# A change to a kernel

A Trainium2 kernel in raw Bass for eight cores. Each change is traced through the code before it is run; then its result is given, and at the end why.

## The inputs

From the reference program:

~~~python
D_MODEL = 2048
BATCH = 8
SEQ = 4096
DEPTH = 1
DEC_BATCH = 16
DEC_SEQ = 2048
MIX_WIDTH = D_MODEL
HEAD_DIM = 128
ATTN_WIDTH = MIX_WIDTH // 2
N_HEADS = ATTN_WIDTH // HEAD_DIM
N_KV = 2
GROUP = N_HEADS // N_KV
KV_WIDTH = N_KV * HEAD_DIM
WINDOW = 128
BLOCK = 128
ROPE_THETA = 10000.0
GMLP_WIDTH = MIX_WIDTH - ATTN_WIDTH
GMLP_HEAD_DIM = 128
N_GMLP_HEADS = GMLP_WIDTH // GMLP_HEAD_DIM
CHUNK = 128
PLE_DIM = 256
EPS = 1e-6
IN_SPLITS = (
    ATTN_WIDTH,
    ATTN_WIDTH + KV_WIDTH,
    ATTN_WIDTH + 2 * KV_WIDTH,
    2 * ATTN_WIDTH + 2 * KV_WIDTH,
    2 * ATTN_WIDTH + 2 * KV_WIDTH + GMLP_WIDTH,
    2 * ATTN_WIDTH + 2 * KV_WIDTH + 2 * GMLP_WIDTH,
)
IN_WIDTH = 2 * ATTN_WIDTH + 2 * KV_WIDTH + 3 * GMLP_WIDTH
def setup_inputs(seed: int = 0) -> dict:
    key = jax.random.key(seed)
    ks = jax.random.split(key, 16)
    f = jnp.float32
    nrm = jax.random.normal
    return {
        "x_prompt": nrm(ks[0], (BATCH, SEQ, D_MODEL), f),
        "x_sample": nrm(ks[1], (DEC_BATCH, DEC_SEQ, D_MODEL), f),
        "p_prompt": nrm(ks[2], (DEPTH, BATCH, SEQ, PLE_DIM), f),
        "p_sample": nrm(ks[3], (DEPTH, DEC_BATCH, DEC_SEQ, PLE_DIM), f),
        "pre_norm_g": 1.0 + 0.05 * nrm(ks[4], (DEPTH, D_MODEL), f),
        "w_in": nrm(ks[5], (DEPTH, D_MODEL, IN_WIDTH), f) * D_MODEL ** -0.5,
        "attn_sink": 0.5 * nrm(ks[6], (DEPTH, N_HEADS), f),
        "gmlp_ln_g": 1.0 + 0.05 * nrm(ks[7], (DEPTH, GMLP_WIDTH), f),
        "gmlp_ln_b": 0.02 * nrm(ks[8], (DEPTH, GMLP_WIDTH), f),
        "gmlp_ws": nrm(ks[9], (DEPTH, N_GMLP_HEADS, CHUNK, CHUNK), f) * CHUNK ** -0.5,
        "gmlp_bs": 1.0 + 0.05 * nrm(ks[10], (DEPTH, N_GMLP_HEADS, CHUNK), f),
        "w_out": nrm(ks[11], (DEPTH, MIX_WIDTH, D_MODEL), f) * MIX_WIDTH ** -0.5,
        "post_norm_g": 1.0 + 0.05 * nrm(ks[12], (DEPTH, D_MODEL), f),
        "w_pe": nrm(ks[13], (DEPTH, PLE_DIM, D_MODEL), f) * PLE_DIM ** -0.5,
        "w_pg": nrm(ks[14], (DEPTH, D_MODEL, D_MODEL), f) * D_MODEL ** -0.5,
    }
~~~

## The kernel

This version passes the check below. Parts that the changes do not touch are left out, as marked.

~~~python
import math
from contextlib import ExitStack
import numpy as np
import concourse.bass as bass
import concourse.mybir as mybir
from concourse.bass_utils import run_bass_kernel_spmd
F32 = mybir.dt.float32
BF16 = mybir.dt.bfloat16
AF = mybir.ActivationFunctionType
ALU = mybir.AluOpType
AX = mybir.AxisListType
D = 2048
INW = 5632
NB = 4
# ... lines 15 to 21 stand in the diff
        self.passed = {}
    def wait_ge(self, sem, value):
        if value > self.passed.get(sem.name, 0):
            self.passed[sem.name] = value
            self.eng.wait_ge(sem, value)
def build(seqs, rows_a, rows_b):
    nc = bass.Bass("TRN2", target_bir_lowering=False)
    def din(name, shape):
        return nc.dram_tensor(name, shape, F32, kind="ExternalInput").ap()
    xin = {"a": din("xa", [rows_a, D]), "b": din("xb", [rows_b, D])}
    pin = {"a": din("pa", [rows_a, 256]), "b": din("pb", [rows_b, 256])}
    yout = {"a": nc.dram_tensor("ya", [rows_a, D], F32, kind="ExternalOutput").ap(),
            "b": nc.dram_tensor("yb", [rows_b, D], F32, kind="ExternalOutput").ap()}
# ... lines 35 to 38 left out
    pre_g = din("pre_g", [1, D])
# ... lines 40 to 46 left out
    win_s = nc.dram_tensor("win_s", [11, 128, 8192], BF16).ap()
    wout_s = nc.dram_tensor("wout_s", [4, 128, 8192], BF16).ap()
    wpg_s = nc.dram_tensor("wpg_s", [4, 128, 8192], BF16).ap()
    wpe_s = nc.dram_tensor("wpe_s", [4, 128, 1024], BF16).ap()
    with ExitStack() as st:
        st.enter_context(nc.allow_non_contiguous_dma(reason="tiny per-partition parameter loads"))
        def sb(name, shape, dt):
            return st.enter_context(nc.sbuf_tensor("sb_" + name, shape, dt))
        def sem(name):
            return st.enter_context(nc.semaphore(name))
        RBt = sb("RB", [128, 12288], BF16)
        hT = RBt[:, :].rearrange("p (k t) -> p k t", k=16)
        hb = sb("hb", [128, 2, 2048], BF16)
# ... lines 60 to 66 stand in the diff
        amT = XHt[:, :].bitcast(BF16).rearrange("p (k t) -> p k t", k=16)
        ys = sb("ys", [128, 4, 2048], F32)
        QTt = sb("QT", [128, 4096], BF16)
        qT = QTt[:, :].rearrange("p (h t) -> p h t", h=8)
# ... lines 71 to 78 stand in the diff
        x1T = GUt[:, :].rearrange("p (k t) -> p k t", k=16)
        NNt = sb("NN", [128, 4096], BF16)
# ... lines 81 to 87 stand in the diff
        ropeA = sb("ropeA", [128, 512], F32)
        ropeB = sb("ropeB", [128, 512], F32)
# ... lines 90 to 95 stand in the diff
        ident = sb("ident", [128, 128], BF16)
        ones = sb("ones", [128, 128], BF16)
        maskP = sb("maskP", [128, 128], BF16)
        maskN = sb("maskN", [128, 128], BF16)
        mf = sb("mf", [128, 128], F32)
# ... lines 101 to 115 stand in the diff
        C_SSQX, C_RX = 0, 6
        C_GSUM, C_GSSQ, C_GMEAN, C_GMSQ, C_GR = 12, 20, 24, 28, 32
        C_YSSQ, C_YT, C_YR = 36, 52, 56
        def col(c):
            return stt[:, c:c + 1]
        w_in_v = w_in.rearrange("(kc p) n -> p kc n", p=128)
        w_out_v = w_out.rearrange("(kc p) n -> p kc n", p=128)
        w_pg_v = w_pg.rearrange("(kc p) n -> p kc n", p=128)
        w_pe_v = w_pe.rearrange("(kc p) n -> p kc n", p=128)
        bank_full = [sem("bank_full%d" % i) for i in range(8)]
        bank_taken = [sem("bank_taken%d" % i) for i in range(8)]
        setup_in = sem("setup_in")
# ... lines 128 to 138 stand in the diff
        xr_in = [sem("xr_in%d" % i) for i in range(4)]
        cs_in = sem("cs_in")
# ... lines 141 to 145 left out
        x_rms = sem("x_rms")
        hb_done = sem("hb_done")
# ... lines 148 to 160 left out
        x1b_done = sem("x1b_done")
# ... lines 162 to 170 left out
        NT = len(tiles)
        KV0, ROPE0, MASK0 = [0], [0], [0]
# ... lines 173 to 181 left out
        def rope_slot(t, r):
            T = tiles[t]
            return r if r < T["nkv"] else T["hl"] + (r - T["nkv"]) % NB
        def rope_before(t, r):
            half = rope_slot(t, r) % 2
            n = ROPE0[t] + r - 1
            while n >= 0:
                u = max(i for i in range(NT) if ROPE0[i] <= n)
                if rope_slot(u, n - ROPE0[u]) % 2 == half:
# ... lines 191 to 193 left out
        def h_block(n):
            u = max(i for i in range(NT) if KV0[i] <= n)
            return u, n - KV0[u]
        def h_slots(t):
            done = {g: [] for g in range(17)}
            begun = {g: [] for g in range(17)}
            if t + 1 < NT:
                left, pend = list(range(tiles[t + 1]["nkv"])), []
                for g in range(0, 16, 2):
                    if len(pend) >= 2:
                        done[g].append(pend.pop(0))
                    if left:
                        begun[g].append(left.pop(0))
                        pend.append(begun[g][-1])
                done[16] = pend
                assert not left
            return done, begun
# ... lines 211 to 245 stand in the diff
            bank, use = PS[key]
            g.wait_ge(bank_full[bank], use + 1)
            return bank
# ... lines 249 to 251 left out
        PIECES = ["kv", "q0", "q1", "vg0", "vg1", "ga0", "ga1", "u0", "u1", "gg0", "gg1",
                  "w0", "w1", "w2", "w3", "pg0", "pg1", "pg2", "pg3"]
        NP = len(PIECES)
        def last_key(n):
            t, pi = divmod(n, NP)
            name = PIECES[pi]
            if name == "kv":
                return ("kv", t, tiles[t]["nkv"] - 1)
            if name[0] == "q":
                return ("q", t, int(name[1]), 3)
            if name[:2] == "vg":
                return ("vg", t, int(name[2]), 3)
            if name[0] == "w":
                return ("w", t, int(name[1]), 3)
            if name[:2] == "pg":
                return ("pga", t, int(name[2]), 3)
            return (name[:-1], t, 4 * int(name[-1]) + 3)
        @block.tensor
        def _(eng):
            g = Gate(eng)
            def take(key):
# ... lines 273 to 275 left out
                g.wait_ge(bank_taken[bank], use)
# ... lines 277 to 288 stand in the diff
                    ins = eng.transpose(out=psb[out_bank][:, c * 128:(c + 1) * 128], in_=src(c), identity=ident[:, :])
                ins.then_inc(bank_full[out_bank], 1)
            def h_transposes(t, s):
                i = (KV0[t] + s) % 2
                for half in range(2):
                    k = take(("h", t, s, half))
                    g.wait_ge(hb_done, KV0[t] + s + 1)
                    transposes(None, lambda c: hb[:, i, (half * 8 + c) * 128:(half * 8 + c + 1) * 128], 8, k)
# ... lines 297 to 301 left out
            def mm_tok(t, key, ws, slot):
# ... lines 303 to 305 left out
                for kc in range(16):
                    ins = eng.matmul(psum[k][:, :], lhsT=hT[:, kc, slot * 128:(slot + 1) * 128],
                                     rhs=wr[:, ws, kc * 512:(kc + 1) * 512], start=(kc == 0), stop=(kc == 15))
                ins.then_inc(bank_full[k], 1)
            def mm_feat(t, key, ws, cg):
                k = take(key)
                c0 = tiles[t]["hl"] * 128
                for kc in range(16):
                    ins = eng.matmul(psum[k][:, :], lhsT=wr[:, ws, kc * 512 + cg * 128:kc * 512 + (cg + 1) * 128],
                                     rhs=hT[:, kc, c0:c0 + 512], start=(kc == 0), stop=(kc == 15))
                ins.then_inc(bank_full[k], 1)
            def att_qk(t, ui):
                T = tiles[t]
                n, gr = ui % NB, ui // NB
# ... lines 320 to 329 left out
            def att_pv(t, ui):
                T = tiles[t]
                gr = ui // NB
                own, js = near(T, ui)
                k_o = take(("o", t, ui))
                g.wait_ge(masked, masks_up_to(t, ui))
# ... lines 336 to 359 left out
            for t, T in enumerate(tiles):
# ... lines 361 to 401 left out
                for i in range(4):
                    ws = weights(t, 11 + i)
                    for b in range(NB):
# ... lines 405 to 407 left out
                        for fc in range(16):
                            ins = eng.matmul(psum[k][:, :], lhsT=amT[:, fc, b * 128:(b + 1) * 128],
                                             rhs=wr[:, ws, fc * 512:(fc + 1) * 512], start=(fc == 0), stop=(fc == 15))
# ... lines 411 to 418 left out
                for b in range(NB):
# ... lines 420 to 426 stand in the diff
                    m = 4 * t + i
                    for b in range(NB):
                        k_a, k_b = take(("pga", t, i, b)), take(("pgb", t, i, b))
                        taken(g, ("x", t, b, 0))
                        taken(g, ("x", t, b, 1))
                        for kc in range(16):
# ... lines 433 to 439 stand in the diff
                                             rhs=wpe[:, m % 2, c * 512:(c + 1) * 512], start=(c == 0), stop=(c == 1))
# ... lines 441 to 446 left out
        def _(eng):
# ... lines 448 to 472 stand in the diff
                g.wait_ge(xh_in[i], 16 * (n // 2 + 1))
                if n >= 2:
                    filled(g, ("h", *h_block(n - 2), 1))
                if t > 0:
                    g.wait_ge(x1_done, 4 * t)
                eng.activation(out=hb[:, i, :], in_=xh[:, i, :], func=AF.Square,
# ... lines 479 to 486 stand in the diff
                if t > 0:
                    g.wait_ge(x1_done, 4 * t)
                out_of(key, eng.copy(out=hT[:, 0:8, s * 128:(s + 1) * 128],
                                     in_=psb[k][:, :].rearrange("p (c t) -> p c t", c=8)))
            def rope_out(t, r):
                T = tiles[t]
                key = ("rt", t, r)
                k = filled(g, key)
                if r < T["nkv"]:
                    nh, dst = 2, kT[:, :, r * 128:(r + 1) * 128]
                else:
                    gr, b = divmod(r - T["nkv"], 4)
                    nh, dst = 4, qT[:, 4 * gr:4 * gr + 4, b * 128:(b + 1) * 128]
                out_of(key, eng.copy(out=dst, in_=psb[k][:, 0:nh * 128].rearrange("p (h t) -> p h t", h=nh)))
            def exps(t, ui):
                T = tiles[t]
                own, js = near(T, ui)
# ... lines 504 to 510 stand in the diff
                    out_of(key, eng.activation(out=PT[:, ui % 2, jj, :], in_=psum[k][:, :], func=AF.Exp, scale=SCALE))
            g.wait_ge(setup_in, 16 * N_SETUP)
            eng.activation(out=esink[:, :], in_=esink[:, :], func=AF.Exp).then_inc(act_setup, 1)
            k = filled(g, "wsT")
            out_of("wsT", eng.copy(out=wsT[:, :, :].rearrange("p h q -> p (h q)"), in_=psb[k][:, :]))
# ... lines 516 to 539 stand in the diff
                        out_of(key, eng.activation(out=gv[:, b, half * 512:(half + 1) * 512], in_=psum[k][:, :],
                                                   func=AF.Gelu, accum_out=col(C_GSUM + 2 * b + half)))
                        if half == 0 and b == 0:
                            rope_out(t, nkv + 7)
                        if half == 1:
                            taken(g, ("vg", t, 0, b))
                            taken(g, ("vg", t, 1, b))
                            eng.activation(out=junk[:, :], in_=gv[:, b, :], func=AF.Square,
                                           accum_out=col(C_GSSQ + b)).then_inc(gv_ssq, 1)
# ... lines 549 to 551 left out
                hooks = {"ga0": [0, 1], "ga1": [2, 3], "u0": [4, 5], "u1": [6, 7], "gg0": [], "gg1": []}
# ... lines 553 to 560 stand in the diff
                        h = 4 * int(name[-1]) + cg
                        key = (name[:-1], t, h)
                        k = filled(g, key)
                        if name[:-1] == "ga":
                            out_of(key, eng.activation(out=gaT[:, h, :], in_=psum[k][:, :], func=AF.Silu))
                        elif name[:-1] == "u":
                            out_of(key, eng.activation(out=uT[:, h, :], in_=psum[k][:, :], func=AF.Gelu))
                        else:
                            n = 8 * t + h
                            if n >= 2:
                                g.wait_ge(gg_done, n - 1)
# ... lines 572 to 581 stand in the diff
                        if t > 0:
                            g.wait_ge(out_done[b], 16 * t)
                        k = filled(g, key)
                        eng.copy(out=ys[:, b, i * 512:(i + 1) * 512], in_=psum[k][:, :])
# ... lines 586 to 588 left out
                        out_of(key, eng.activation(out=junk[:, js * 512:(js + 1) * 512], in_=psum[k][:, :],
                                                   func=AF.Square, accum_out=col(C_YSSQ + 4 * b + i)))
                key = ("p", t)
                k = filled(g, key)
                filled(g, ("qk", t, 7, len(near(T, 7)[1]) - 1))
                out_of(key, eng.copy(out=pT.rearrange("p c t -> p (c t)"), in_=psb[k][:, :]))
# ... lines 595 to 597 left out
                def cast(b):
# ... lines 599 to 607 stand in the diff
                    if b + 1 < NB:
                        cast(b + 1)
                    for half in range(2):
                        key = ("x", t, b, half)
                        k = filled(g, key)
                        out_of(key, eng.copy(out=x1T[:, half * 8:half * 8 + 8, b * 128:(b + 1) * 128],
                                             in_=psb[k][:, :].rearrange("p (c t) -> p c t", c=8)))
                done, begun = h_slots(t)
                filled(g, ("sp", t, 3, 1))
                for i in range(4):
                    for b in range(NB):
                        n = 4 * i + b
                        key = ("pga", t, i, b)
                        k = filled(g, key)
                        if n >= 2:
                            taken(g, ("pgb", t, (n - 2) // 4, (n - 2) % 4))
# ... lines 624 to 631 left out
        def _(eng):
# ... lines 633 to 636 left out
            def step(ins):
                ins.then_inc(dve_step, 1)
# ... lines 639 to 663 stand in the diff
                eng.tensor_scalar(out=col(C_RX + s), in0=col(C_SSQX + s), scalar1=1.0 / D, scalar2=EPS,
# ... lines 665 to 670 stand in the diff
                out_of(key, eng.tensor_copy(out=hT[:, 8:16, s * 128:(s + 1) * 128],
                                            in_=psb[k][:, :].rearrange("p (c t) -> p c t", c=8)))
            def rope(t, r, key, nh, release):
                slot = rope_slot(t, r)
                w = nh * 128
                k = filled(g, key)
# ... lines 677 to 683 left out
                eng.tensor_tensor(out=av, in0=psv, in1=cosb.unsqueeze(1).unsqueeze(1).to_broadcast([128, nh, 2, 64]),
                                  op=ALU.mult)
                eng.tensor_tensor(out=bv[:, :, 0, :], in0=psv[:, :, 1, :],
                                  in1=sinb.unsqueeze(1).to_broadcast([128, nh, 64]), op=ALU.mult)
                ins = eng.tensor_tensor(out=bv[:, :, 1, :], in0=psv[:, :, 0, :],
                                        in1=sinb.unsqueeze(1).to_broadcast([128, nh, 64]), op=ALU.mult)
# ... lines 690 to 692 left out
            def att_out(t, ui):
                gr, n = ui // NB, ui % NB
                rs = ui % 2
# ... lines 696 to 703 left out
                key = ("o", t, ui)
                k_o = filled(g, key)
                after_step()
                out_of(key, eng.tensor_tensor(out=tmpA[:, rs, :], in0=psum[k_o][:, :], in1=Rr[:, rs, :], op=ALU.mult))
                taken(g, key)
                for h in range(4):
                    taken(g, ("ga", t, 4 * gr + h))
                eng.tensor_tensor(out=amT[:, 4 * gr:4 * gr + 4, n * 128:(n + 1) * 128],
                                  in0=tmpA[:, rs, :].rearrange("p (h q) -> p h q", h=4),
                                  in1=gaT[:, 4 * gr:4 * gr + 4, n * 128:(n + 1) * 128], op=ALU.mult).then_inc(am_att, 1)
            g.wait_ge(setup_in, 16 * N_SETUP)
            eng.tensor_copy(out=wsb, in_=wsf).then_inc(dve_setup, 1)
            for half in range(2):
                key = ("wsum", half)
                k = filled(g, key)
                for h4 in range(4):
                    h = 4 * half + h4
                    ins = eng.scalar_tensor_tensor(out=Bias[:, h, :], in0=psum[k][:, h4 * 128:(h4 + 1) * 128],
                                                   scalar=lnb[:, h:h + 1], in1=bs_bc[:, h * 128:(h + 1) * 128],
                                                   op0=ALU.mult, op1=ALU.add)
                out_of(key, ins)
            g.wait_ge(act_setup, 1)
# ... lines 726 to 750 stand in the diff
                gr_ = stt[:, C_GR:C_GR + 4]
# ... lines 752 to 755 left out
                step(eng.tensor_scalar(out=mean, in0=mean, scalar1=1.0 / 1024, scalar2=None, op0=ALU.mult))
                after_step()
                step(eng.tensor_tensor(out=msq, in0=mean, in1=mean, op=ALU.mult))
                after_step()
                step(eng.scalar_tensor_tensor(out=gr_, in0=gssq, scalar=1.0 / 1024, in1=msq, op0=ALU.mult, op1=ALU.subtract))
# ... lines 761 to 765 left out
                for b in range(NB):
                    eng.tensor_scalar(out=nn[:, b, :], in0=gv[:, b, :], scalar1=stt[:, C_GMEAN + b:C_GMEAN + b + 1],
                                      scalar2=stt[:, C_GR + b:C_GR + b + 1],
                                      op0=ALU.subtract, op1=ALU.mult).then_inc(nn_done, 1)
                hooks = {"ga0": [], "ga1": [0, 1], "u0": [2, 3], "u1": [4, 5], "gg0": [6, 7], "gg1": []}
# ... lines 771 to 778 stand in the diff
                        if name[:-1] == "gg":
# ... lines 780 to 782 left out
                            eng.tensor_tensor(out=uT[:, h, :], in0=uT[:, h, :], in1=sg[:, cg % 2, :],
                                              op=ALU.mult).then_inc(gg_done, 1)
                for b in range(NB):
                    for hq in range(2):
                        key = ("sp", t, b, hq)
                        rs = hq
                        k = filled(g, key)
                        for h in range(4):
                            hh = 4 * hq + h
                            ins = eng.scalar_tensor_tensor(out=tmpA[:, rs, h * 128:(h + 1) * 128],
                                                           in0=psum[k][:, h * 128:(h + 1) * 128], scalar=lng[:, hh:hh + 1],
                                                           in1=Bias[:, hh, :], op0=ALU.mult, op1=ALU.add)
# ... lines 795 to 797 left out
                        eng.tensor_tensor(out=amT[:, 8 + 4 * hq:8 + 4 * hq + 4, b * 128:(b + 1) * 128],
                                          in0=tmpA[:, rs, :].rearrange("p (h q) -> p h q", h=4),
                                          in1=uT[:, 4 * hq:4 * hq + 4, b * 128:(b + 1) * 128],
                                          op=ALU.mult).then_inc(am_sp, 1)
# ... lines 802 to 806 left out
                eng.tensor_scalar(out=yr, in0=yt, scalar1=1.0 / D, scalar2=EPS, op0=ALU.mult, op1=ALU.add).then_inc(y_var, 1)
# ... lines 808 to 810 left out
                for b in range(NB):
# ... lines 812 to 815 left out
                    eng.tensor_tensor(out=ys[:, b, :], in0=ys[:, b, :], in1=xrl[b], op=ALU.add).then_inc(x1_done, 1)
                done, begun = h_slots(t)
                for i in range(4):
                    for b in range(NB):
# ... lines 820 to 826 left out
                        g.wait_ge(x1b_done, 4 * t + 4)
# ... lines 828 to 836 left out
        def _(eng):
# ... lines 838 to 843 left out
            for (dst, sign, cmp) in ((ident, -1, ALU.is_equal), (maskP, -1, ALU.is_ge), (maskN, 1, ALU.is_ge)):
# ... lines 845 to 847 left out
                setup(eng.tensor_copy(out=dst[:, :], in_=mf[:, :]))
            setup(eng.memset(ones[:, :], 1.0))
            def rope_add(t, r, key, nh):
# ... lines 851 to 856 left out
                if before is not None:
                    filled(g, ("rt", *before))
                else:
                    filled(g, "wsT")
                taken(g, key)
# ... lines 862 to 874 stand in the diff
                            m = maskP if s < own else maskN
                            taken(g, ("qk", t, ui, jj))
# ... lines 877 to 884 stand in the diff
            def load_cs(t):
                T = tiles[t]
# ... lines 887 to 891 left out
            def load_xh(t, s):
                T = tiles[t]
                n = KV0[t] + s
                if t > 0:
                    filled(g, ("w", t - 1, 3, 3))
                if n >= 2:
                    g.wait_ge(hb_done, n - 1)
                eng.dma_start(out=xh[:, n % 2, :], in_=xin[T["which"]][rows(T, s - T["hl"]), :]).then_inc(xh_in[n % 2], 16)
            def load_piece(n):
# ... lines 901 to 954 stand in the diff
            load(wsf, ws_d.rearrange("h p q -> p h q"))
# ... lines 956 to 968 stand in the diff
                        filled(g, ("h", t, T["nkv"] - 1, 1))
# ... lines 970 to 983 stand in the diff
                            for s in begun[4 * i + b]:
# ... lines 985 to 987 left out
                            if i == 3:
                                g.wait_ge(y_out, 16 * t + 12 + b + 1)
                                eng.dma_start(out=yout[T["which"]][rows(T, b), :], in_=ys[:, b, :]).then_inc(out_done[b], 16)
# ... lines 991 to 997 stand in the diff
    return np.concatenate([np.cos(ang), np.sin(ang)], axis=1).astype(np.float32)
_NC_CACHE = {}
def _weights_map(pre_norm_g, w_in, attn_sink, gmlp_ln_g, gmlp_ln_b, gmlp_ws, gmlp_bs, w_out, post_norm_g, w_pe, w_pg):
    c = np.ascontiguousarray
    return {
        "w_in": c(w_in[0]), "w_out": c(w_out[0]), "w_pg": c(w_pg[0]), "w_pe": c(w_pe[0]),
        "pre_g": c(pre_norm_g[0:1]), "post_g": c(post_norm_g[0:1]), "sink": c(attn_sink[0:1]),
# ... lines 1005 to 1031 left out
~~~

## The check

Each version is built for the chip and then run in the instruction-level simulator with its race detector on. The run must end, and the outputs must be finite and agree with the reference within bounds. A version can fail by a data race, a semaphore race, a deadlock, NaN or inf, wrong values, a read of memory that it has not written, or a refusal by the build. The simulator fills memory that was never written with NaN and refuses most reads of bytes that still belong to an earlier tile. The race detector takes semaphore waits and drains, with what follows from them, as order. Queue order serves between TensorE's matmuls and transposes, except in the row-tile case below; on another engine it does not order a compute instruction's write after an earlier compute instruction's read, whatever the distance. It also counts as data races, when nothing orders them, two engines on one PSUM bank and 32-partition quadrant, reads included; two matmuls from different row tiles of one tiling mode into one bank and quadrant; and two Pool instructions in which different Q7 cores both read or both write the same 16 partitions, the cores being counted from each operand's start partition. A wait on an engine's compute instruction covers its earlier compute instructions. Most reads of SBUF or PSUM bytes last written under another tensor's name are refused, padding included.

## Change 1, to the kernel above

~~~diff
--- before.py
+++ after.py
@@ -15,7 +15,6 @@
 EPS = 1e-6
 SCALE = 128.0 ** -0.5
 WIN_ORDER = [2, 0, 1, 7, 8, 3, 4, 5, 6, 9, 10]
-N_SCRATCH = 36
 class Gate:
     def __init__(self, eng):
         self.eng = eng
@@ -60,7 +59,6 @@
         rbf = RBt[:, :].bitcast(F32)
         xrl = [rbf[:, 0:2048], rbf[:, 2048:4096], rbf[:, 4096:6144],
                hb[:, :, :].rearrange("p s c -> p (s c)").bitcast(F32)]
-        x1b = sb("x1b", [128, 2, 2048], BF16)
         XHt = sb("XH", [128, 4096], F32)
         xh = XHt[:, :].rearrange("p (s c) -> p s c", s=2)
         gv = XHt[:, :].rearrange("p (b c) -> p b c", b=4)
@@ -71,8 +69,9 @@
         pf = QTt[:, 0:2048].bitcast(F32).rearrange("p (b c) -> p b c", b=4)
         pbb = QTt[:, 2048:3072].rearrange("p (b c) -> p b c", b=4)
         pT = QTt[:, 3072:4096].rearrange("p (c t) -> p c t", c=2)
-        kT = sb("kT", [128, 2, 768], BF16)
-        vv = sb("vv", [128, 6, 256], BF16)
+        KVt = sb("KV", [128, 3072], BF16)
+        kT = KVt[:, 0:1536].rearrange("p (g t) -> p g t", g=2)
+        vv = KVt[:, 1536:3072].rearrange("p (s c) -> p s c", s=6)
         GUt = sb("GU", [128, 8192], BF16)
         gaT = GUt[:, 0:4096].rearrange("p (h t) -> p h t", h=8)
         uT = GUt[:, 4096:8192].rearrange("p (h t) -> p h t", h=8)
@@ -81,7 +80,9 @@
         nn = NNt[:, :].rearrange("p (b c) -> p b c", b=4)
         sig = NNt[:, 0:2048].bitcast(F32).rearrange("p (s c) -> p s c", s=2)
         tmp2 = NNt[:, 2048:4096].bitcast(F32).rearrange("p (s c) -> p s c", s=2)
-        PT = sb("PT", [128, 2, 3, 512], BF16)
+        PTt = sb("PT", [128, 3072], BF16)
+        PT = PTt[:, :].rearrange("p (u j c) -> p u j c", u=2, j=3)
+        x1b = [PTt[:, 0:2048], KVt[:, 0:2048]]
         Rr = sb("Rr", [128, 2, 512], F32)
         tmpA = sb("tmpA", [128, 2, 512], F32)
         sg = sb("sg", [128, 2, 512], F32)
@@ -90,6 +91,7 @@
         qr = sb("qr", [128, 2, 512], BF16)
         junk = sb("junk", [128, 1024], BF16)
         postg = sb("postg", [128, 2048], F32)
+        preg = sb("preg", [128, 2048], F32)
         cs = sb("cs", [128, 6, 128], F32)
         Bias = sb("Bias", [128, 8, 128], F32)
         wsT = sb("wsT", [128, 8, 128], BF16)
@@ -101,15 +103,11 @@
         esink = sb("esink", [128, 8], F32)
         lng = sb("lng", [128, 8], F32)
         lnb = sb("lnb", [128, 8], F32)
-        gk = sb("gk", [128, 16], F32)
         stt = sb("stt", [128, 64], F32)
         wr = sb("wr", [128, 2, 8192], BF16)
         wpe = sb("wpe", [128, 2, 1024], BF16)
         psum = [st.enter_context(nc.psum_tensor("ps%d" % i, [128, 512], F32)) for i in range(8)]
         psb = [p[:, :].bitcast(BF16) for p in psum]
-        stF = [ys[:, 0, :], ys[:, 1, :], ys[:, 2, :]]
-        ybf = ys[:, 3, :].bitcast(BF16)
-        stB = [ybf[:, 0:2048], ybf[:, 2048:4096]]
         bs_bc = tmpA[:, :, :].rearrange("p s c -> p (s c)")
         wsf = sg[:, :, :].rearrange("p s (h q) -> p (s h) q", h=4)
         wsb = qr[:, :, :].rearrange("p s (h q) -> p (s h) q", h=4)
@@ -128,11 +126,10 @@
         pool_setup = sem("pool_setup")
         act_setup = sem("act_setup")
         dve_setup = sem("dve_setup")
-        conv_in = [sem("conv_in%d" % i) for i in range(3)]
-        conv_act = sem("conv_act")
-        conv_dve = sem("conv_dve")
-        win_kept = [sem("win_kept%d" % i) for i in range(2)]
-        scratch_kept = [sem("scratch_kept%d" % i) for i in range(2)]
+        wr_kept = [sem("wr_kept%d" % i) for i in range(2)]
+        wpe_kept = [sem("wpe_kept%d" % i) for i in range(2)]
+        wr_cast = [sem("wr_cast%d" % i) for i in range(2)]
+        wpe_cast = [sem("wpe_cast%d" % i) for i in range(2)]
         wr_in = [sem("wr_in%d" % i) for i in range(2)]
         wpe_in = [sem("wpe_in%d" % i) for i in range(2)]
         xh_in = [sem("xh_in%d" % i) for i in range(2)]
@@ -211,35 +208,14 @@
         def rows(T, s):
             r0 = T["row0"] + (T["b0"] + s) * 128
             return slice(r0, r0 + 128)
-        jobs = []
-        scratch_srcs = []
-        for (wv, kept) in ((w_out_v, wout_s), (w_pg_v, wpg_s)):
-            for i in range(4):
-                for q in range(4):
-                    scratch_srcs.append((wv[:, 4 * q:4 * q + 4, i * 512:(i + 1) * 512],
-                                         kept[i, :, q * 2048:(q + 1) * 2048], 4))
-        for i in range(4):
-            scratch_srcs.append((w_pe_v[:, :, i * 512:(i + 1) * 512], wpe_s[i, :, :], 2))
-        jobs_of = {}
-        def plan_jobs():
-            n_scratch = 0
-            for pi in range(-1, 11):
-                first = len(jobs)
-                if pi + 1 < 11:
-                    jobs.extend(("win", pi + 1, q) for q in range(4))
-                if pi >= 0:
-                    for _ in range(4):
-                        if n_scratch < N_SCRATCH:
-                            jobs.append(("scratch", n_scratch, 0))
-                            n_scratch += 1
-                jobs_of[pi] = range(first, len(jobs))
-        plan_jobs()
-        def act_jobs_to(j):
-            return (j + 1) // 2
-        def dve_jobs_to(j):
-            return j // 2 + 1
-        def last_job_of_win(pi):
-            return jobs.index(("win", pi, 3))
+        def piece_in(n):
+            if n < NP:
+                return wr_cast[n % 2], 16 * (n // 2 + 1)
+            return wr_in[n % 2], 16 * (n // 2 + 1 - (10 if n % 2 == 0 else 9))
+        def wpe_loaded(m):
+            if m < 4:
+                return wpe_cast[m % 2], 16 * (m // 2 + 1)
+            return wpe_in[m % 2], 16 * (m // 2 - 1)
         PS = {}
         block = st.enter_context(nc.Block())
         def filled(g, key):
@@ -277,12 +253,7 @@
                 return bank
             def weights(t, pi):
                 n = t * NP + pi
-                if n < 11:
-                    j = last_job_of_win(n)
-                    g.wait_ge(conv_act, act_jobs_to(j))
-                    g.wait_ge(conv_dve, dve_jobs_to(j))
-                else:
-                    g.wait_ge(wr_in[n % 2], 16 * (n // 2 + 1) - 16 * (6 if n % 2 == 0 else 5))
+                g.wait_ge(*piece_in(n))
                 return n % 2
             def transposes(key, src, n, out_bank):
                 for c in range(n):
@@ -420,7 +391,7 @@
                     for half in range(2):
                         k = take(("x", t, b, half))
                         g.wait_ge(x1b_done, 4 * t + b + 1)
-                        transposes(None, lambda c: x1b[:, b % 2, (half * 8 + c) * 128:(half * 8 + c + 1) * 128], 8, k)
+                        transposes(None, lambda c: x1b[b % 2][:, (half * 8 + c) * 128:(half * 8 + c + 1) * 128], 8, k)
                 done, begun = h_slots(t)
                 for i in range(4):
                     ws = weights(t, 15 + i)
@@ -433,7 +404,7 @@
                             ins = eng.matmul(psum[k_a][:, :], lhsT=x1T[:, kc, b * 128:(b + 1) * 128],
                                              rhs=wr[:, ws, kc * 512:(kc + 1) * 512], start=(kc == 0), stop=(kc == 15))
                         ins.then_inc(bank_full[k_a], 1)
-                        g.wait_ge(wpe_in[m % 2], 16 * (m // 2 + 1))
+                        g.wait_ge(*wpe_loaded(m))
                         taken(g, ("p", t))
                         for c in range(2):
                             ins = eng.matmul(psum[k_b][:, :], lhsT=pT[:, c, b * 128:(b + 1) * 128],
@@ -448,25 +419,6 @@
             g = Gate(eng)
             def out_of(key, ins):
                 ins.then_inc(bank_taken[PS[key][0]], 1)
-            def convert(pi):
-                for j in jobs_of[pi]:
-                    if j % 2 == 1:
-                        kind, n, q = jobs[j]
-                        g.wait_ge(conv_in[j % 3], 16 * (j // 3 + 1))
-                        if kind == "win":
-                            if n >= 2:
-                                filled(g, last_key(n - 2))
-                                g.wait_ge(win_kept[n % 2], 16 * (n // 2))
-                            for kc in range(4):
-                                ins = eng.mul(out=wr[:, n % 2, q * 2048 + kc * 512:q * 2048 + (kc + 1) * 512],
-                                              in_=stF[j % 3][:, kc * 512:(kc + 1) * 512],
-                                              mul=gk[:, 4 * q + kc:4 * q + kc + 1])
-                        else:
-                            w = scratch_srcs[n][2] * 512
-                            if n >= 2:
-                                g.wait_ge(scratch_kept[n % 2], 16 * (n // 2))
-                            ins = eng.copy(out=stB[n % 2][:, 0:w], in_=stF[j % 3][:, 0:w])
-                        ins.then_inc(conv_act, 1)
             def h_begin(t, s):
                 n = KV0[t] + s
                 i = n % 2
@@ -479,8 +431,6 @@
                                accum_out=col(C_SSQX + s)).then_inc(x_ssq, 1)
                 g.wait_ge(x_var, n + 1)
                 eng.sqrt(out=col(C_RX + s), in_=col(C_RX + s)).then_inc(x_sd, 1)
-                g.wait_ge(x_rms, n + 1)
-                eng.mul(out=hb[:, i, :], in_=xh[:, i, :], mul=col(C_RX + s)).then_inc(hb_done, 1)
             def h_out(t, s):
                 key = ("h", t, s, 0)
                 k = filled(g, key)
@@ -504,7 +454,7 @@
                 if ui >= 2:
                     filled(g, ("d", t, ui - 2))
                 elif t > 0:
-                    filled(g, ("d", t - 1, ui + 6))
+                    filled(g, ("x", t - 1, 2, 1))
                 for jj in range(len(js)):
                     key = ("qk", t, ui, jj)
                     k = filled(g, key)
@@ -516,24 +466,18 @@
             for s in range(tiles[0]["nkv"]):
                 h_begin(0, s)
                 h_out(0, s)
-            convert(-1)
             for t, T in enumerate(tiles):
                 nkv = T["nkv"]
-                if t == 0:
-                    convert(0)
                 if t > 0:
-                    filled(g, ("d", t - 1, 7))
+                    filled(g, ("x", t - 1, 3, 1))
                     filled(g, ("pgb", t - 1, 3, 3))
                 for s in range(1, nkv):
                     rope_out(t, s - 1)
                 for gr in range(2):
-                    if t == 0:
-                        convert(1 + gr)
                     for b in range(NB):
                         rope_out(t, nkv + 4 * gr + b - 1)
+                g.wait_ge(hb_done, KV0[t + 1])
                 for half in range(2):
-                    if t == 0:
-                        convert(3 + half)
                     for b in range(NB):
                         key = ("vg", t, half, b)
                         k = filled(g, key)
@@ -553,8 +497,6 @@
                 for pi in range(5, 11):
                     name = PIECES[pi]
                     qk = hooks[name]
-                    if t == 0:
-                        convert(pi)
                     for cg in range(4):
                         if cg == 2 and qk:
                             exps(t, qk[0])
@@ -572,10 +514,6 @@
                             out_of(key, eng.activation(out=sg[:, cg % 2, :], in_=psum[k][:, :], func=AF.Silu))
                     if qk:
                         exps(t, qk[1])
-                if t == 0:
-                    g.wait_ge(conv_dve, len(jobs) // 2)
-                    g.wait_ge(scratch_kept[0], 16 * N_SCRATCH // 2)
-                    g.wait_ge(scratch_kept[1], 16 * N_SCRATCH // 2)
                 for i in range(4):
                     for b in range(NB):
                         key = ("w", t, i, b)
@@ -599,9 +537,9 @@
                     g.wait_ge(x1_done, 4 * t + b + 1)
                     if b >= 2:
                         filled(g, ("x", t, b - 2, 1))
-                    elif t > 0:
-                        filled(g, ("x", t - 1, b + 2, 1))
-                    eng.copy(out=x1b[:, b % 2, :], in_=ys[:, b, :]).then_inc(x1b_done, 1)
+                    else:
+                        filled(g, ("d", t, 7))
+                    eng.copy(out=x1b[b % 2], in_=ys[:, b, :]).then_inc(x1b_done, 1)
                 g.wait_ge(am_sp, 8 * t + 8)
                 cast(0)
                 for b in range(NB):
@@ -639,25 +577,6 @@
                 steps[0] += 1
             def after_step():
                 g.wait_ge(dve_step, steps[0])
-            def convert(pi):
-                for j in jobs_of[pi]:
-                    if j % 2 == 0:
-                        kind, n, q = jobs[j]
-                        g.wait_ge(conv_in[j % 3], 16 * (j // 3 + 1))
-                        if kind == "win":
-                            if n >= 2:
-                                filled(g, last_key(n - 2))
-                                g.wait_ge(win_kept[n % 2], 16 * (n // 2))
-                            for kc in range(4):
-                                ins = eng.tensor_scalar(out=wr[:, n % 2, q * 2048 + kc * 512:q * 2048 + (kc + 1) * 512],
-                                                        in0=stF[j % 3][:, kc * 512:(kc + 1) * 512],
-                                                        scalar1=gk[:, 4 * q + kc:4 * q + kc + 1], scalar2=None, op0=ALU.mult)
-                        else:
-                            w = scratch_srcs[n][2] * 512
-                            if n >= 2:
-                                g.wait_ge(scratch_kept[n % 2], 16 * (n // 2))
-                            ins = eng.tensor_copy(out=stB[n % 2][:, 0:w], in_=stF[j % 3][:, 0:w])
-                        ins.then_inc(conv_dve, 1)
             def h_begin(t, s):
                 n = KV0[t] + s
                 g.wait_ge(x_ssq, n + 1)
@@ -665,6 +584,9 @@
                                   op0=ALU.mult, op1=ALU.add).then_inc(x_var, 1)
                 g.wait_ge(x_sd, n + 1)
                 eng.reciprocal(out=col(C_RX + s), in_=col(C_RX + s)).then_inc(x_rms, 1)
+                g.wait_ge(x_rms, n + 1)
+                eng.scalar_tensor_tensor(out=hb[:, n % 2, :], in0=xh[:, n % 2, :], scalar=col(C_RX + s), in1=preg[:, :],
+                                         op0=ALU.mult, op1=ALU.mult).then_inc(hb_done, 1)
             def h_out(t, s):
                 key = ("h", t, s, 1)
                 k = filled(g, key)
@@ -726,25 +648,17 @@
             for s in range(tiles[0]["nkv"]):
                 h_begin(0, s)
                 h_out(0, s)
-            convert(-1)
             for t, T in enumerate(tiles):
                 nkv = T["nkv"]
-                if t == 0:
-                    convert(0)
                 if t > 0:
-                    filled(g, ("d", t - 1, 7))
+                    filled(g, ("x", t - 1, 3, 1))
                 for s in range(nkv):
                     key = ("kv", t, s)
                     k = rope(t, s, key, 2, False)
                     out_of(key, eng.tensor_copy(out=vv[:, s, :], in_=psum[k][:, 256:512]))
                 for gr in range(2):
-                    if t == 0:
-                        convert(1 + gr)
                     for b in range(NB):
                         rope(t, nkv + 4 * gr + b, ("q", t, gr, b), 4, True)
-                if t == 0:
-                    convert(3)
-                    convert(4)
                 gs = stt[:, C_GSUM:C_GSUM + 8].rearrange("p (b t) -> p b t", t=2)
                 mean = stt[:, C_GMEAN:C_GMEAN + 4]
                 msq = stt[:, C_GMSQ:C_GMSQ + 4]
@@ -771,8 +685,6 @@
                 for pi in range(5, 11):
                     name = PIECES[pi]
                     pv = hooks[name]
-                    if t == 0:
-                        convert(pi)
                     for cg in range(4):
                         if cg in (1, 3) and len(pv) > cg // 2:
                             att_out(t, pv[cg // 2])
@@ -862,13 +774,40 @@
                 eng.tensor_tensor(out=qv[:, :, 0, :], in0=av[:, :, 0, :], in1=bv[:, :, 0, :], op=ALU.subtract)
                 eng.tensor_tensor(out=qv[:, :, 1, :], in0=av[:, :, 1, :], in1=bv[:, :, 1, :],
                                   op=ALU.add).then_inc(qr_done, 1)
+            def cast_in(n):
+                if n >= 2:
+                    filled(g, last_key(n - 2))
+                    g.wait_ge(wr_kept[n % 2], 16 * (n // 2))
+                if n < 11:
+                    src = w_in_v[:, :, WIN_ORDER[n] * 512:(WIN_ORDER[n] + 1) * 512]
+                elif n < 15:
+                    src = w_out_v[:, :, (n - 11) * 512:(n - 10) * 512]
+                else:
+                    src = w_pg_v[:, :, (n - 15) * 512:(n - 14) * 512]
+                eng.dma_start(out=wr[:, n % 2, :].rearrange("p (k c) -> p k c", k=16), in_=src).then_inc(wr_cast[n % 2], 16)
+            def cast_in_pe(m):
+                if m >= 2:
+                    filled(g, ("pgb", 0, m - 2, 3))
+                    g.wait_ge(wpe_kept[m % 2], 16 * (m // 2))
+                eng.dma_start(out=wpe[:, m % 2, :].rearrange("p (k c) -> p k c", k=2),
+                              in_=w_pe_v[:, :, m * 512:(m + 1) * 512]).then_inc(wpe_cast[m % 2], 16)
+            cast_in(0)
             for t, T in enumerate(tiles):
+                if t == 0:
+                    cast_in(1)
                 for s in range(T["nkv"]):
                     rope_add(t, s, ("kv", t, s), 2)
                 for gr in range(2):
+                    if t == 0:
+                        cast_in(2 + gr)
                     for b in range(NB):
                         rope_add(t, T["nkv"] + 4 * gr + b, ("q", t, gr, b), 4)
+                if t == 0:
+                    for n in range(4, 7):
+                        cast_in(n)
                 for ui in range(8):
+                    if t == 0 and ui in (2, 4, 6):
+                        cast_in(6 + ui // 2)
                     own, js = near(T, ui)
                     for jj, s in enumerate(js):
                         if s != own:
@@ -877,8 +816,20 @@
                             pv = PT[:, ui % 2, jj, :].rearrange("p (h q) -> p h q", h=4)
                             eng.tensor_tensor(out=pv, in0=pv, in1=m[:, :].unsqueeze(1).to_broadcast([128, 4, 128]),
                                               op=ALU.mult).then_inc(masked, 1)
+                if t == 0:
+                    for n in range(10, 16):
+                        cast_in(n)
+                    cast_in_pe(0)
+                    cast_in_pe(1)
                 g.wait_ge(pf_in, 16 * (t + 1))
                 eng.tensor_copy(out=pbb, in_=pf).then_inc(p_cast, 1)
+                if t == 0:
+                    cast_in(16)
+                    for i in range(1, 4):
+                        if 16 + i < NP:
+                            cast_in(16 + i)
+                        if i + 1 < 4:
+                            cast_in_pe(i + 1)
         @block.sync
         def _(eng):
             g = Gate(eng)
@@ -901,54 +852,34 @@
                 t, pi = divmod(n, NP)
                 if pi < 11:
                     src = win_s[WIN_ORDER[pi], :, :]
-                    g.wait_ge(win_kept[0], 16 * 6)
-                    g.wait_ge(win_kept[1], 16 * 5)
                 else:
                     src = wout_s[pi - 11, :, :] if pi < 15 else wpg_s[pi - 15, :, :]
-                    g.wait_ge(scratch_kept[0], 16 * N_SCRATCH // 2)
-                    g.wait_ge(scratch_kept[1], 16 * N_SCRATCH // 2)
                 filled(g, last_key(n - 2))
-                if n < 13:
-                    g.wait_ge(win_kept[n % 2], 16 * (6 if n % 2 == 0 else 5))
+                g.wait_ge(wr_kept[0], 16 * 10)
+                g.wait_ge(wr_kept[1], 16 * 9)
                 eng.dma_start(out=wr[:, n % 2, :], in_=src).then_inc(wr_in[n % 2], 16)
+            def keep_piece(n):
+                if n < 11:
+                    dst = win_s[WIN_ORDER[n], :, :]
+                else:
+                    dst = wout_s[n - 11, :, :] if n < 15 else wpg_s[n - 15, :, :]
+                g.wait_ge(wr_cast[n % 2], 16 * (n // 2 + 1))
+                eng.dma_start(out=dst, in_=wr[:, n % 2, :]).then_inc(wr_kept[n % 2], 16)
+            def keep_wpe(m):
+                g.wait_ge(wpe_cast[m % 2], 16 * (m // 2 + 1))
+                eng.dma_start(out=wpe_s[m, :, :], in_=wpe[:, m % 2, :]).then_inc(wpe_kept[m % 2], 16)
             def load_wpe(t, i):
                 m = 4 * t + i
                 if m >= 2:
                     filled(g, ("pgb", (m - 2) // 4, (m - 2) % 4, 3))
-                g.wait_ge(scratch_kept[0], 16 * N_SCRATCH // 2)
-                g.wait_ge(scratch_kept[1], 16 * N_SCRATCH // 2)
+                g.wait_ge(wpe_kept[0], 32)
+                g.wait_ge(wpe_kept[1], 32)
                 eng.dma_start(out=wpe[:, m % 2, :], in_=wpe_s[i, :, :]).then_inc(wpe_in[m % 2], 16)
-            def convert(pi):
-                for j in jobs_of[pi]:
-                    kind, n, q = jobs[j]
-                    if j >= 3:
-                        if (j - 3) % 2 == 1:
-                            g.wait_ge(conv_act, act_jobs_to(j - 3))
-                        else:
-                            g.wait_ge(conv_dve, dve_jobs_to(j - 3))
-                    if kind == "win":
-                        p = WIN_ORDER[n]
-                        eng.dma_start(out=stF[j % 3].rearrange("p (k c) -> p k c", k=4),
-                                      in_=w_in_v[:, 4 * q:4 * q + 4, p * 512:(p + 1) * 512]).then_inc(conv_in[j % 3], 16)
-                        if q == 3:
-                            g.wait_ge(conv_act, act_jobs_to(j))
-                            g.wait_ge(conv_dve, dve_jobs_to(j))
-                            eng.dma_start(out=win_s[p, :, :], in_=wr[:, n % 2, :]).then_inc(win_kept[n % 2], 16)
-                    else:
-                        src, dst, nk = scratch_srcs[n]
-                        eng.dma_start(out=stF[j % 3][:, 0:nk * 512].rearrange("p (k c) -> p k c", k=nk),
-                                      in_=src).then_inc(conv_in[j % 3], 16)
-                        if j % 2 == 1:
-                            g.wait_ge(conv_act, act_jobs_to(j))
-                        else:
-                            g.wait_ge(conv_dve, dve_jobs_to(j))
-                        eng.dma_start(out=dst, in_=stB[n % 2][:, 0:nk * 512]).then_inc(scratch_kept[n % 2], 16)
             load = lambda out, in_: eng.dma_start(out=out, in_=in_).then_inc(setup_in, 16)
             load(postg[:, :], post_g.partition_broadcast(128))
             load(esink[:, :], sink.partition_broadcast(128))
             load(bs_bc, bs_d.partition_broadcast(128))
-            for kc in range(16):
-                load(gk[:, kc:kc + 1], pre_g[0:1, kc * 128:(kc + 1) * 128].rearrange("o p -> p o"))
+            load(preg[:, :], pre_g.partition_broadcast(128))
             for h in range(8):
                 load(lng[:, h:h + 1], ln_g[0:1, h * 128:(h + 1) * 128].rearrange("o p -> p o"))
                 load(lnb[:, h:h + 1], ln_b[0:1, h * 128:(h + 1) * 128].rearrange("o p -> p o"))
@@ -956,13 +887,14 @@
             load_cs(0)
             for s in range(tiles[0]["nkv"]):
                 load_xh(0, s)
-            convert(-1)
             for t, T in enumerate(tiles):
                 for pi, name in enumerate(PIECES):
                     n = t * NP + pi
-                    if n < 11:
-                        convert(pi)
-                    if n + 1 >= 11 and n + 1 < NT * NP:
+                    if t == 0:
+                        keep_piece(n)
+                        if pi >= 15:
+                            keep_wpe(pi - 15)
+                    if n + 1 >= NP and n + 1 < NT * NP:
                         load_piece(n + 1)
                     if name == "w0":
                         filled(g, ("gg", t, 7))
@@ -970,14 +902,15 @@
                         for b in range(NB):
                             eng.dma_start(out=xrl[b], in_=xin[T["which"]][rows(T, b), :]).then_inc(xr_in[b], 16)
                     if name == "w3":
-                        load_wpe(t, 0)
+                        if t > 0:
+                            load_wpe(t, 0)
                         filled(g, ("qk", t, 7, len(near(T, 7)[1]) - 1))
                         r0 = T["row0"] + T["b0"] * 128
                         eng.dma_start(out=pf, in_=pin[T["which"]][r0:r0 + NB * 128, :].rearrange("(b p) c -> p b c", p=128)
                                       ).then_inc(pf_in, 16)
                     if name[:2] == "pg":
                         i = int(name[2])
-                        if i + 1 < 4:
+                        if i + 1 < 4 and t > 0:
                             load_wpe(t, i + 1)
                         done, begun = h_slots(t)
                         for b in range(NB):
@@ -991,7 +924,7 @@
             for b in range(NB):
                 g.wait_ge(out_done[b], 16 * NT)
     return nc
-N_SETUP = 36
+N_SETUP = 21
 def _cs_table():
     inv = 1.0 / (10000.0 ** (np.arange(0, 128, 2, dtype=np.float32) / np.float32(128)))
     ang = np.arange(4096, dtype=np.float32)[:, None] * inv[None, :].astype(np.float32)
~~~

### Trace

1. The hunks in order:
 - N_SCRATCH removed.
 - The x1b tensor removed (128x2x2048 BF16, 8192 B a partition).
 - kT and vv become views of one tensor `KVt` (3072 BF16). PT becomes a view of `PTt` (3072). `x1b = [PTt[:, 0:2048], KVt[:, 0:2048]]`.
 - `preg` added (8192 B), `gk` removed (64 B), staging views stF and stB on ys removed.
 - Nine conversion semaphores leave; eight enter (wr_kept, wpe_kept, wr_cast, wpe_cast).
 - Job tables replaced by `piece_in` and `wpe_loaded`.
 - PE: weight waits and x1b indexing.
 - ACT: `convert` gone, the hb multiply gone, exps and tile-start waits moved from "d" to "x", a `hb_done` wait before vg, cast waits changed, the ys guard gone.
 - DVE: `convert` gone, hb written by `scalar_tensor_tensor`, tile-start wait changed.
 - Pool: `cast_in` and `cast_in_pe` DMAs.
 - SP: `keep_piece`, `keep_wpe`, reduced load waits; gk loads become one preg load; N_SETUP 21.

2. Space and counts. SBUF: -8192 +8192 -64 bytes, with KV and PT equal to their parts (kT 1536 + vv 1536; 2x3x512 = 3072). No growth. Setup loads: postg, esink, bs_bc, preg = 4; lng and lnb = 16; wsf = 1; total 21. The old count was 3+16+16+1 = 36. Both agree.

3. Cast DMA legality. `eng.dma_start(out=wr[...]..., in_=src)` has F32 source and BF16 destination on the Pool queue. The Trainium skill's DMA page ties a cast to SWDGE, so this queue is the right one. Shapes: source [128,16,512], destination "p (k c)" with k=16, c=512; wpe [128,2,512]. Element kc*512+c matches the matmul's `wr[:, ws, kc * 512...]`. Each DMA has 128x16 = 2048 runs of 512 elements, 128 per engine over 16 engines. Legal; DRAM copies keep that layout.

4. Counts of the weight semaphores. Pieces 0, 2, ..., 18 are ten on slot 0; 1, ..., 17 are nine on slot 1. `piece_in(0)` = 16, `piece_in(9)` = 80 on slot 1, `piece_in(18)` = 160. n=19: 16*(10-9) = 16 on wr_in[1]; n=20: 16*(11-10) = 16 on wr_in[0]. For wpe: m=3 waits wpe_cast[1] >= 32, m=4 waits wpe_in[0] >= 16, m=6 waits 32. All match one increment of 16 per DMA.

5. Can two DMAs fill one semaphore together? cast n waits `wr_kept[n % 2], 16 * (n // 2)`, so piece n-2 has been cast and stored. keep n waits cast n. So each of wr_cast and wr_kept has one DMA in flight. load_piece(19) waits wr_kept 160 and 144, exactly ten and nine stores, and `filled(g, last_key(17))` for PE's reads. This orders the DRAM reads of win_s after the writes too. load_wpe(1,0) waits wpe_kept 32 and 32, two stores each, and pgb(0,2,3). No race there.

6. Does Pool's serial order deadlock in tile 0?
 - cast 0 and 1 wait for nothing new. cast 2 waits kv's last fill, which needs cast 0, h and kv rope_adds that precede cast 2 on Pool. cast 3 waits q0's last fill; the four q0 rope_adds precede it only after cast 2, and q0 uses cast 1.
 - cast 4 waits q1 (piece 2), cast 5 vg0 (piece 3), cast 6 vg1 (piece 4). ACT drains vg after rope work Pool has already issued.
 - Masks 0 and 1 need exps 0 and 1 of ga0 (piece 5, cast). cast 7 waits ga0. cast 8 waits ga1, whose hook is pv 0 and 1 (masks 0 and 1 done). Masks 2 and 3 precede cast 8.
 - cast 9 waits u0, with pv 2 and 3 (masks done). Masks 6 and 7 precede cast 10; gg0 with piece 9 needs them. cast 10 waits u1, with pv 4 and 5.
 The PE hook placement is left out; DVE's printed hooks give this order. No cycle.

7. The tail of tile 0. cast 11 waits gg0, 12 gg1, 13 w0, 14 w1, 15 w2. SP stores each in turn; at w3 it stores 14, then loads pf. Pool after cast 15 waits pf_in = 16, which needs only cast 14. Then cast 16 waits w3. SP at pg0 stores 15 and wpe 0 and issues the xh loads for groups 0-3. cast 17 waits pga(0,0,3); wpe 2 waits pgb(0,0,3) and wpe_kept[0] = 16. SP at pg1 stores 16 and wpe 1 and loads xh for groups 4-7; cast 18 waits pga(0,1,3) and wr_kept[0] = 144, pieces 0-16. Each wait is met before its dependents. wpe 3 waits pgb(0,1,3). No hang.

8. hb on DVE. ACT's Square writes hb and increments x_ssq; DVE waits x_ssq, so the write-after-write order holds and xh's arrival, awaited by ACT, carries over. The scalar is read after `g.wait_ge(x_rms, n + 1)`, DVE's own reciprocal; the Trainium skill says same-engine program order is insufficient for that, and the wait supplies it. preg was loaded before DVE's setup_in wait. Operands are SBUF from partition 0; output [128,2048] BF16. Legal.

9. Who may now overwrite what DVE reads late? xh: load_xh waits `hb_done, n - 1`, which covers block n-2. gv over XH: `g.wait_ge(hb_done, KV0[t + 1])` precedes vg; DVE issued these blocks before the tile, so the wait is met. hb: ACT's next Square waits h fill of n-2, and PE waited hb_done. col(C_RX+s) next tile: DVE rewrites it after x_ssq from an ACT that already passed the hb_done wait. Ordered. KV0's appending lines are left out; `h_block` and `load_xh`-style indexing use it as a running total.

10. x1b in PT, slot 0. Elements 0-2047 cover unit 0 whole and unit 1's first strip. cast(0) waits x1_done and `filled(g, ("d", t, 7))`. Could an "o" matmul still read PT? x1_done follows the w matmuls, whose amT needed every attention output, so all o reads are done. Pool's mask writes precede PE's reads. The next tile's exps 0 and 1 wait x(t-1,2,1), the last transpose from slot 0. Closed.

11. x1b in KV, slot 1: all kT and vv slots 0 and 1. Reads by qk and PV end before d 7; vv's DVE writes precede x1_done. cast(3) waits x(1,1). Next tile: ACT's kT copies and DVE's vv copies both come after `filled(g, ("x", t - 1, 3, 1))`. Could early h work of t+1 write KV? It writes hb and hT, not KV; kv extraction is in the tile body. Same tensor names throughout, so no stale-name read.

12. Removed guards. The ys wait on scratch stores protected stF/stB, which no longer exist; out_done still guards later tiles. Does removing DVE's conversions expose tmpA, where bs_bc was read? The reciprocal's own x_rms wait in h_begin(0) follows those reads and covers them. ACT's sg writes follow wsT's fill, after wsf's cast; Pool's qr writes wait "wsT". Closed.

13. Values. pre_norm_g has moved from w_in's rows to hb: (x*r*g) @ w. The stored win_s is likewise unscaled, so later tiles agree. Only BF16 rounding changes.

14. Weighing: no fault found. The riskiest new accesses are the x1b casts over PT and KV, closed by the d 7 and x1_done waits and by the x(t-1,2,1) and x(t-1,3,1) waits. Next is Pool's long chain of casts, which the hand trace completes. Residual risk lies in left-out PE lines and builder limits. The forecast is a pass.

Verdict before the run: it passes the check (chance of passing: 85 in 100).

### Result

The version passed the check. It also gave the right result on a Trainium2 chip.

## Why change 1 passed

A near version deadlocked:

~~~text
DeadlockException: Deadlock detected!
simulate(): machine quiescent with 5 timeline(s) still parked — deadlock:
  Core 0: PE waits for SP, SP waits for DVE, DVE waits for PE.
  Core 0: PE is stuck at I-1537 (EventSemaphore, just before kernel.py:410): wpe_in0 (Sem130) is 0 and must be >= 16. SP I-43073 (DMACopy, kernel.py:877) would add 16, but comes 64 instructions after I-43009, where SP is stuck; 29 more instructions would add to it.
[cut]
~~~

From that version to this one:

~~~diff
--- before.py
+++ after.py
@@ -405,5 +405,5 @@
                                              rhs=wr[:, ws, kc * 512:(kc + 1) * 512], start=(kc == 0), stop=(kc == 15))
                         ins.then_inc(bank_full[k_a], 1)
-                        g.wait_ge(wpe_in[m % 2], 16 * (m // 2 + 1))
+                        g.wait_ge(*wpe_loaded(m))
                         taken(g, ("p", t))
                         for c in range(2):
~~~

The change holds because every consumer of a weight slot now waits on the semaphore that its own loader raises. In the first tile `cast_in_pe` fills `wpe` from Pool and raises `wpe_cast`, while `load_wpe` runs only `if t > 0`. The easiest break is the second weight operand in the gate loop: `wpe_loaded(m)` returns `wpe_cast[m % 2], 16 * (m // 2 + 1)` for m below 4 and `wpe_in[m % 2], 16 * (m // 2 - 1)` after.

The near version kept `g.wait_ge(wpe_in[m % 2], 16 * (m // 2 + 1))`. At m = 0 that asks `wpe_in0` for 16. The message shows PE at I-1537 with `wpe_in0` at 0, and the SP DMA I-43073 that would add 16 sits 64 instructions after I-43009, where SP is stuck. SP waits for DVE and DVE for PE, which closes the cycle. The rule comes from the code and the message: a count raised only by a later instruction that is blocked behind a cycle of waits through the waiting engine never arrives.

With the new wait, m = 0 needs 16 on `wpe_cast[0]`, raised by `cast_in_pe(0)`, whose guards start at m = 2. Later tiles match too: m = 4 asks for 16 and m = 6 for 32 on `wpe_in[0]`, after one and two loads.

The trace in hindsight. The forecast was right. Step 4 decided it: it recounts `wpe_loaded` as 32 on wpe_cast[1] at m=3, 16 at m=4 and 32 at m=6, the very wait the near version got wrong. Steps 6 and 7 trace Pool's chain without a cycle, and the pass settles that doubt in the simulator. The chip run gave the right result as well. Step 3's 2048 runs per DMA hold for the `wr` casts alone: a `wpe` cast has 128x2 = 256. Step 6 rests on left-out PE lines for the hook placement, step 9 on the left-out lines that append to KV0, step 10 on the left-out lines behind x1_done, and step 11 on the left-out lines of `att_pv` for the PV reads ending before d 7.

To carry over. When a first pass of a loop gets its weights from a different loader and semaphore, check each consumer's wait for that pass and recount the later passes' thresholds without the loads that moved.
